# A change to a kernel

A Trainium2 kernel in raw Bass. Each change is traced through the code before it is run; then its result is given, and at the end why.

## The inputs

From the reference program:

~~~python
D_MODEL = 1024
BATCH = 1
SEQ = 1024
DEPTH = 1
DEC_BATCH = 8
DEC_SEQ = 1
PAST_LEN = 4096
PAGE_SIZE = 128
HEAD_DIM = 64
D_ATTN = D_MODEL // 2
N_HEADS = D_ATTN // HEAD_DIM
D_CONV = D_MODEL - D_ATTN
CONV_WIDTH = 3
WIN_KEYS = 128
DILATIONS = (1, 4, 16)
MAX_WINDOW = WIN_KEYS * max(DILATIONS)
N_GROUPS = 4
EXPERTS_PER_GROUP = 8
N_EXPERTS = N_GROUPS * EXPERTS_PER_GROUP
TOP_K = 2
D_EXPERT = D_MODEL // 2
MOE_BLOCK = 128
EPS = 1e-6
NEG = -1e30
kernel_name = 'hymba_dilated_shortconv_hmoe_step'
_drawn_inputs = setup_inputs
def setup_inputs(seed: int = 0) -> dict:
    key = jax.random.key(seed)
    ks = jax.random.split(key, 20)
    w_buf = min(MAX_WINDOW, PAST_LEN)
    def nrm(k, shape, scale):
        return jax.random.normal(k, shape, jnp.float32) * scale
    def gain(k, shape):
        return 1.0 + 0.01 * jax.random.normal(k, shape, jnp.float32)
    return {
        'x_prompt': nrm(ks[0], (BATCH, SEQ, D_MODEL), 1.0),
        'x_sample': nrm(ks[1], (DEC_BATCH, DEC_SEQ, D_MODEL), 1.0),
        'cache_k': nrm(ks[2], (DEPTH, DEC_BATCH, w_buf, N_HEADS, HEAD_DIM), 1.0),
        'cache_v': nrm(ks[3], (DEPTH, DEC_BATCH, w_buf, N_HEADS, HEAD_DIM), 1.0),
        'state_conv': nrm(ks[4], (DEPTH, DEC_BATCH, CONV_WIDTH - 1, D_CONV), 1.0),
        'norm_mix': gain(ks[5], (DEPTH, D_MODEL)),
        'w_in': nrm(ks[6], (DEPTH, D_MODEL, 3 * D_ATTN + 3 * D_CONV), D_MODEL ** -0.5),
        'conv_w': nrm(ks[7], (DEPTH, CONV_WIDTH, D_CONV), CONV_WIDTH ** -0.5),
        'norm_out_attn': gain(ks[8], (DEPTH, D_ATTN)),
        'norm_out_conv': gain(ks[9], (DEPTH, D_CONV)),
        'w_out': nrm(ks[10], (DEPTH, D_MODEL, D_MODEL), D_MODEL ** -0.5),
        'norm_ffn': gain(ks[11], (DEPTH, D_MODEL)),
        'w_router_group': nrm(ks[12], (DEPTH, D_MODEL, N_GROUPS), D_MODEL ** -0.5),
        'b_router_group': nrm(ks[13], (DEPTH, N_GROUPS), 0.01),
        'w_router_expert': nrm(ks[14], (DEPTH, D_MODEL, N_EXPERTS), D_MODEL ** -0.5),
        'b_router_expert': nrm(ks[15], (DEPTH, N_EXPERTS), 0.01),
        'w_gate': nrm(ks[16], (DEPTH, N_EXPERTS, D_MODEL, D_EXPERT), D_MODEL ** -0.5),
        'w_up': nrm(ks[17], (DEPTH, N_EXPERTS, D_MODEL, D_EXPERT), D_MODEL ** -0.5),
        'w_down': nrm(ks[18], (DEPTH, N_EXPERTS, D_EXPERT, D_MODEL), D_EXPERT ** -0.5),
        'norm_final': gain(ks[19], (D_MODEL,)),
    }
def setup_inputs(seed=0):
    import zlib
    import numpy as np
    out = dict(_drawn_inputs(seed))
    spreads = {}
    factors = {'norm_mix': 2.959,
     'norm_out_attn': 4.3,
     'norm_out_conv': 4.614,
     'norm_ffn': 3.223,
     'b_router_group': 8.0,
     'b_router_expert': 4.92,
     'norm_final': 5.648}
    for name, (base, spread) in spreads.items():
        noise = np.random.default_rng([zlib.crc32(name.encode()), seed]).standard_normal(out[name].shape)
        drawn = base * np.exp(spread * noise) if base else spread * noise
        out[name] = __import__('jax').numpy.asarray(drawn.astype(out[name].dtype))
    for name, factor in factors.items():
        out[name] = (out[name] * factor).astype(out[name].dtype)
    return out
~~~

## The kernel

This version passes the check below. Parts that the changes do not touch are left out, as marked.

~~~python
from contextlib import ExitStack
import numpy as np
import concourse.bass as bass
from concourse import mybir
F32 = mybir.dt.float32
F32R = mybir.dt.float32r
I32 = mybir.dt.int32
ALU = mybir.AluOpType
ACT = mybir.ActivationFunctionType
X = mybir.AxisListType.X
P = 128
D = 1024
KD = D // P
SEQ = 1024
NS = 8
NTOK = SEQ + NS
NT = SEQ // P + 1
NQ = SEQ // P
# ... lines 19 to 27 left out
CLS = P // STRIDE
# ... lines 29 to 31 left out
NE = 32
NGRP = 4
# ... lines 34 to 36 left out
HEAD = 64
TAIL = SLOTS - HEAD
QUART = 256
FIRST = NGRP
LAST = NGRP
EARLY = 4
MID = NE - FIRST
LIGHT = 9 + LAST
HEAVY = MID - LIGHT
MORE = -(-(NTOK + TAIL) // SLOTS) - 1
OVER = (2 * NTOK + LIGHT * TAIL) // SLOTS + 1
NCOL = FIRST + OVER
# ... lines 49 to 56 left out
def rows(t):
    return P if t < NQ else NS
KNOWN = NTOK - 2 * P
def token_row(t):
    return P * (t - 2) if t >= 2 else KNOWN + P * t
# ... lines 62 to 87 left out
def program(nc, a):
    with ExitStack() as ctx:
        def sb(name, shape, dt=F32):
            return ctx.enter_context(nc.sbuf_tensor(name, shape, dt))
        def sem(name):
            return ctx.enter_context(nc.semaphore(name))
        base = -(-nc.sbuf_base // 32) * 32
        def at(name, offset, shape, dt=F32):
            return nc.alloc_sbuf_tensor_at(name, [P] + list(shape), dt, offset=base + offset)[:]
# ... lines 97 to 104 left out
        XRES, WEI, TMP, END = 10112, 47104, 194560, 212832
        TENTH = 210784
# ... lines 107 to 117 left out
        gates = keep("gates", [2, NT])
        gidx = keep("gidx", [NCOL], I32)
        sidx = keep("sidx", [NCOL], I32)
# ... lines 121 to 126 left out
        ident, ramp = cst[:, 0:P], cst[:, P:2 * P]
        before, ones = cst[:, 2 * P:3 * P], cst[:, 3 * P:4 * P]
# ... lines 129 to 131 left out
        half_of, quarter_of = (cst[:, 4 * P + 2 * NT + i:4 * P + 2 * NT + i + 1] for i in (1, 2))
# ... lines 133 to 188 left out
        xres = at("xres", XRES, [NT, D])
# ... lines 190 to 242 left out
        def unit(i):
            return WEI + 16384 * i
        RING = (0, 6, 7, 2, 4, 1, 3, 5, None, 8)
        ring = [at(f"expert_w{i}", TENTH if u is None else unit(u), [2 * HALF]) for i, u in enumerate(RING)]
        def by_rows(w):
            return w.rearrange("p (k n) -> p k n", k=KD)
# ... lines 249 to 257 stand in the diff
        sidx_t = pack("sidx_tail", [NCOL], I32)
        gmid = pack("gidx_mid", [MID], I32)
        smid = pack("sidx_mid", [MID], I32)
        smid_t = pack("sidx_mid_tail", [MID], I32)
        emid = pack("expert_mid", [MID], I32)
        r_key = pack("r_load", [MID])
# ... lines 264 to 279 left out
        xg = pack("x_rows", [D])
        xg_first = at("x_rows_first", MISC, [D])
        xT = pack("xT", [KD, SLOTS])
        y_head = pack("y_halves", [D // 2])
        y_tail = pack("y_quarters", [QUART])
# ... lines 285 to 305 stand in the diff
        y_halves = y_d.rearrange("r (h c) -> (r h) c", h=2)
        y_quarters = y_d.rearrange("r (q c) -> (r q) c", q=4)
# ... lines 308 to 387 left out
        class Flow:
            def __init__(self, tag):
                self.rows_in = sem(f"{tag}_rows_in")
                self.sent = sem(f"{tag}_sent")
# ... lines 392 to 394 left out
                self.head_done = sem(f"{tag}_head_done")
# ... lines 396 to 399 left out
                self.tail_hid = sem(f"{tag}_tail_hid")
# ... lines 401 to 403 left out
                self.y_done = sem(f"{tag}_y_done")
                self.tail_out = sem(f"{tag}_tail_out")
                self.y_out = sem(f"{tag}_y_out")
                self.staged = sem(f"{tag}_staged")
                self.held = sem(f"{tag}_held")
        first = Flow("expert")
        landed = [sem(f"weights_in{i}") for i in range(len(RING))]
        more_in = sem("more_in")
        sorted_in = sem("experts_sorted")
# ... lines 413 to 424 stand in the diff
        fin_out = sem("fin_out")
        out_sent = [sem(f"out_sent{s}") for s in range(NO)]
# ... lines 427 to 470 left out
        def unload_queries(scale, i, n, ps):
            cols = columns_of("q", n)
# ... lines 473 to 543 left out
        rank_at = list(range(HEAVY, HEAVY + EARLY))
# ... lines 545 to 550 left out
        TAILS = tails[NE]
# ... lines 552 to 577 left out
        def _(sp):
# ... lines 579 to 639 left out
            for emptied, last in ((act_emptied, taken["act"]), (dve_emptied, taken["dve"])):
                sp.wait_ge(emptied, last)
# ... lines 642 to 649 left out
            for k in range(KD):
# ... lines 651 to 653 left out
                    sp.wait_ge(o_ready, 4)
                if k >= 4:
                    sp.wait_ge(wo_ready, k - 3)
                sp.dma_start(wo_raw[k % 4], a["w_out"][k * P:(k + 1) * P, :]).then_inc(wo_in[k % 4], 16)
            for c in range(NT):
                sp.dma_start(y_d[P * c:P * c + rows(c), :], a["zeros"][0:rows(c), :]).then_inc(y_cleared, 16)
            sp.wait_ge(pv_done, LAST_FAR)
            sp.dma_start(gffn, a["norm_ffn"].partition_broadcast(P)).then_inc(router_in, 16)
            sp.wait_ge(sample_held, 2)
            sp.dma_start(wr, a["w_router"]).then_inc(router_in, 16)
            sp.dma_start(gffn_k, a["gain_ffn"]).then_inc(router_in, 16)
            sp.dma_start(rbias, a["b_router"].partition_broadcast(P)).then_inc(router_in, 16)
            for t in turn[1:3] + turn[0:1] + turn[3:NT]:
# ... lines 667 to 670 left out
                src = a["x_prompt"][t * P:(t + 1) * P, :] if t < NQ else a["x_sample"]
                sp.dma_start(xres[0:rows(t), t, :], src).then_inc(xres_in[t], 16)
            def load_weights(i, of={}):
# ... lines 674 to 676 left out
                else:
                    if b not in of:
                        pick = rank_at[b - FIRST]
                        of[b] = sp.value_load(emid[0:1, pick:pick + 1], min_val=0, max_val=NE - 1)
                    where = bass.ds(of[b] * P, P)
                for h in range(2):
                    sp.dma_start(ring[i % len(RING)][:, h * HALF:(h + 1) * HALF],
                                 a[f"w_{kind}"][where, h * HALF:(h + 1) * HALF]).then_inc(landed[i % len(RING)], 16)
# ... lines 685 to 704 left out
            for i in range(len(RING), len(items)):
                kind, b = items[i - len(RING)]
                if kind == "down":
                    sp.wait_ge(first.y_done, b + 1)
                elif heavy[b]:
                    sp.wait_ge(first.tail_done, tails[b] + 1)
                else:
                    sp.wait_ge(first.head_done, b + 1)
                if items[i][1] == FIRST:
                    sp.wait_ge(sorted_in, 1)
# ... lines 715 to 734 stand in the diff
                    for kind, place in (("gate", 2), ("up", 3), ("down", 4)):
                        for h in range(2):
# ... lines 737 to 754 stand in the diff
            sp.wait_ge(kn_out, 16 * MA * 4)
        @block.tensor
        def _(pe):
            mm = nc.tensor.matmul
            pe.wait_ge(pool_step, 1)
            pe.wait_ge(norm_in, 16)
            for half in range(2):
                ins = mm(bank(4 + half), ones_row, gmix_row[:, half * 512:(half + 1) * 512], start=True, stop=True)
            ins.then_inc(gmix_spread, 1)
            pe.wait_ge(const_in, 16)
            def keep_clock(n, out, width):
                for _ in range(n):
                    mm(out[:, 0:width], ident, cst[:, 0:width], start=True, stop=True, skip_group_check=True)
            keep_clock(2, bank(6), 256)
            def proj(g):
# ... lines 770 to 789 left out
                else:
# ... lines 791 to 797 left out
                    cols = columns_of(kind, n)
# ... lines 799 to 931 left out
            def weigh_values(n):
# ... lines 933 to 952 left out
                for chunk in range(far_chunks(i)):
                    keys = far_keys(i, chunk)
                    probs = pt[n % 2][0:keys, 2 + chunk, :, :].rearrange("p (h e) q -> p h e q", h=2)
                    for c in range(STRIDE):
                        cols = slice(CLS * c, CLS * (c + 1))
# ... lines 958 to 1090 left out
            def turn_places():
# ... lines 1092 to 1095 left out
                ins.then_inc(placed_turned, 1)
# ... lines 1097 to 1133 left out
            def head_gate_up(f, n, gate, gate_in, up, up_in, uses, behind=None, warm=0):
# ... lines 1135 to 1149 left out
                ins.then_inc(f.head_done, 1)
            def tail_gate_up(f, m, gate, up):
                if not isinstance(m, int) or m > 0:
                    pe.wait_ge(f.tail_hid, m)
# ... lines 1154 to 1159 left out
            def turn_hidden(f, n, m):
# ... lines 1161 to 1163 left out
                pe.wait_ge(f.tail_hid, m + 1)
# ... lines 1165 to 1173 left out
            def tail_down(f, t, w, hT):
                if not isinstance(t, int) or t > 0:
                    pe.wait_ge(f.tail_out, 2 * t)
# ... lines 1177 to 1182 left out
            def down(f, n, t, w, w_in, uses, hT, between=None):
# ... lines 1184 to 1189 left out
                if not isinstance(n, int) or n > 0:
                    pe.wait_ge(f.y_out, 2 * n)
                for m in range(DE // P):
                    for half in range(2):
                        ins = mm(bank(2)[HEAD * half:HEAD * (half + 1), :], hT[:, m, 0:HEAD],
                                 w[:, m, half * 512:(half + 1) * 512], start=(m == 0), stop=(m == DE // P - 1),
                                 skip_group_check=True)
                ins.then_inc(f.y_done, 1)
# ... lines 1198 to 1212 left out
                turn_hidden(first, b, tails[b])
                turn_next_rows(b)
# ... lines 1215 to 1224 stand in the diff
                    down_of(b - 1, lambda: turn_next_rows(b))
                    if heavy[b]:
                        turn_hidden(first, b, tails[b])
                    else:
                        turn_hidden_head(first, b)
# ... lines 1230 to 1236 stand in the diff
                pe.wait_ge(first.y_out, 2 * NE)
                place_further()
                with pe.Fori(0, more, 1) as o:
                    n = pe.snap(o + NE)
                    loads = pe.snap(96 * o + 96)
                    t = pe.snap(o + TAILS)
# ... lines 1243 to 1245 left out
                    head_gate_up(first, n, gate, more_in, up, more_in, (loads, loads))
                    tail_gate_up(first, t, gate, up)
# ... lines 1248 to 1271 stand in the diff
            ps = group_psum(g)
            if kind == "k":
                return copy(kT[:, i, n * TC:(n + 1) * TC], ps[:, 0:TC])
            if kind == "rows":
                return copy(srow[:, i, :], ps[0:NS, :])
            if kind == "v":
                return copy(vT[i % 2][:, n * TC:(n + 1) * TC], ps[:, 0:TC])
            if kind == "vn":
                return copy(srow[:, 2, i * P:(i + 1) * P], ps[0:NS, 0:P])
        @block.scalar
        def _(act):
# ... lines 1283 to 1287 left out
            def square_sum(t):
# ... lines 1289 to 1291 left out
                nc.scalar.activation(std_x[0:w, t:t + 1], ssq_x[0:w, t:t + 1], ACT.Sqrt, bias=eps[0:w, :],
                                     scale=1.0 / D).then_inc(std_ready, 1)
            def upper_weights(t):
# ... lines 1295 to 1298 left out
                nc.scalar.copy(w_hi[t % 2], w_raw[t % 3]).then_inc(w_hi_ready, 1)
            def store_turned(turned, name, m, count, out):
                act.wait_ge(blocks_turned, count)
                for b in range(P // 32):
                    cols = slice(m * P + 32 * b, m * P + 32 * (b + 1))
# ... lines 1304 to 1312 left out
            for g, (kind, i, n) in enumerate(groups):
# ... lines 1314 to 1350 left out
                if tiles.index((kind, i)) == VALUES_AT + NS // 2 - 1:
                    act.wait_ge(spv_used, NS)
                    nc.scalar.copy(kv[:, 0, 0:NS * P], bank(4, 2)).then_inc(sample_copied, 1)
# ... lines 1354 to 1362 left out
            def copy_pT(n):
                if n >= 2:
                    act.wait_ge(pv_done, n - 1)
                for g in units_of(n, "act"):
                    keys, cols = unit_area(g)
                    act.wait_ge(pT_ready, g + 1)
                    nc.scalar.copy(pt[n % 2].rearrange("p s k q -> p s (k q)")[0:keys, units[g][1], 0:cols],
                                   unit_psum(g)[0:keys, 0:cols]).then_inc(pT_act, 1)
# ... lines 1371 to 1387 left out
            def hold_sample():
# ... lines 1389 to 1392 left out
                nc.scalar.copy(s_held[1], bank(SAMPLE_BANK)[:, P:512]).then_inc(sample_held, 1)
            def bring_sample():
# ... lines 1395 to 1397 left out
                nc.scalar.copy(bank(SAMPLE_BACK)[:, P:512], s_held[1]).then_inc(sample_held, 1)
            def roots_both():
                act.wait_ge(s_attn, 5)
                for p in range(2):
                    w = rows(turn[p])
                    cols = slice(2 * p, 2 * p + 2)
# ... lines 1404 to 1411 left out
            def squares(p, parts=(0, 1, 2, 3)):
# ... lines 1413 to 1423 left out
                cols = slice(t * P, t * P + w)
# ... lines 1425 to 1459 left out
            def root_ffn(p):
# ... lines 1461 to 1466 left out
                nc.scalar.activation(std_f[0:w, c:c + 1], ssq_f[0:w, c:c + 1], ACT.Sqrt, bias=eps[0:w, :],
                                     scale=1.0 / D).then_inc(std_f_ready, 1)
# ... lines 1469 to 1487 left out
            def copy_rows(f, n, slots=SLOTS):
                for half in range(2):
                    act.wait_ge(f.xT_ready, 2 * n + (half + 1))
                    turned = bank(4 + half).rearrange("p (k i r) -> p k r i", k=4, i=32)
                    nc.scalar.copy(xT[:, 4 * half:4 * half + 4, 0:slots].rearrange("p k (r i) -> p k r i", i=32),
                                   turned[:, :, 0:slots // 32, :]).then_inc(f.xT_done, 1)
            def silu_head(f, n):
                act.wait_ge(f.head_done, n + 1)
                if not isinstance(n, int) or n > 0:
                    act.wait_ge(f.head_hid, n)
                nc.scalar.activation(sg[0:HEAD, :], bank(0)[HEAD:P, :], ACT.Silu).then_inc(f.head_silu, 1)
            def silu_tail(f, t):
                act.wait_ge(f.tail_done, t + 1)
                if not isinstance(t, int) or t > 0:
                    act.wait_ge(f.tail_hid, t)
                nc.scalar.activation(sg[HEAD:P, 0:QUART], bank(1)[0:HEAD, 0:QUART], ACT.Silu).then_inc(f.tail_silu, 1)
# ... lines 1504 to 1512 stand in the diff
            nc.scalar.activation(r_g, r_g, ACT.Exp)
            nc.scalar.activation(r_v, r_v, ACT.Exp).then_inc(gexp_ready, 1)
            act.wait_ge(out_misc, 16 * 4)
            for b in range(NE):
# ... lines 1517 to 1523 stand in the diff
                    copy_tail_y(first, tails[b - 1])
                if b + 1 < NE:
                    copy_rows(first, b + 1, SLOTS if heavy[b + 1] else HEAD)
                if b >= 1:
# ... lines 1528 to 1541 stand in the diff
                    copy_rows(first, n)
                    silu_head(first, n)
# ... lines 1544 to 1565 stand in the diff
                    act.wait_ge(fin_out, i - 1)
                nc.scalar.activation(std_f[0:w, c:c + 1], ssq_f[0:w, c:c + 1], ACT.Sqrt, bias=eps[0:w, :],
                                     scale=1.0 / D).then_inc(fin_std, 1)
# ... lines 1569 to 1572 left out
        def _(dve):
# ... lines 1574 to 1603 left out
            def own_scores():
# ... lines 1605 to 1607 left out
                vec.tensor_tensor(sscore[0:NS, 3, :].rearrange("p (b h) -> p b h", b=NS),
                                  ssm.rearrange("p (b h) -> p b h", b=NS),
                                  own_sum.unsqueeze(1).broadcast_to([NS, NS, H]), ALU.add).then_inc(scored, 1)
            def conv(m):
# ... lines 1612 to 1621 left out
                vec.tensor_copy(uout[:, m, :], u[:, SEQ:NTOK + 2]).then_inc(u_ready, 1)
# ... lines 1623 to 1719 left out
            def copy_pT(n):
                if n >= 2:
                    dve.wait_ge(pv_done, n - 1)
                for g in units_of(n, "dve"):
                    keys, cols = unit_area(g)
                    dve.wait_ge(pT_ready, g + 1)
                    vec.tensor_copy(pt[n % 2].rearrange("p s k q -> p s (k q)")[0:keys, units[g][1], 0:cols],
                                    unit_psum(g)[0:keys, 0:cols]).then_inc(pT_dve, 1)
# ... lines 1728 to 1737 left out
            def lower_wo(k):
                dve.wait_ge(wo_hi_ready, k + 1)
                vec.scalar_tensor_tensor(out=wo_lo[:, :, k, :], in0=wo_raw[k % 4].rearrange("p (h n) -> p h n", h=2),
                                         scalar=gout[:, k:k + 1], in1=wo_hi[:, :, k, :].bitcast(F32), op0=ALU.mult,
                                         op1=ALU.subtract).then_inc(wo_ready, 1)
# ... lines 1743 to 1882 left out
            def rows_known(e):
                tab = bank(7)[:, e:e + 1]
                row, drop = r_row, r_tab2[:, 0:1]
# ... lines 1886 to 1890 left out
                vec.tensor_copy(gi_s, row).then_inc(routed, 1)
            def choose_rows(p, e):
# ... lines 1893 to 1898 left out
                vec.scalar_tensor_tensor(out=spread(chosen[p % 2][0:w, :]), in0=in_turn(ramp[0:w, :]),
                                         scalar=unchosen[p % 2][0:w, :],
                                         in1=in_turn(ranks_of(p)[0:w, e:e + 1].broadcast_to([w, P])),
                                         op0=ALU.add, op1=ALU.is_equal).then_inc(chosen_ready, 1)
            def slots_of(p):
# ... lines 1904 to 1919 left out
                for c in range(2):
                    vec.tensor_scalar(spread(hot_slot[c][0:w, :]), in_turn(ramp[0:w, :]), r_r[0:w, c, t:t + 1],
                                      r_val[0:w, c:c + 1], ALU.is_equal, ALU.mult).then_inc(hot_ready, 1)
# ... lines 1923 to 1936 left out
            vec.tensor_tensor(wr, wr, gffn_k.unsqueeze(2).broadcast_to([P, KD, NR]), ALU.mult).then_inc(wr_ready, 1)
# ... lines 1938 to 2006 left out
            def sort(ins):
                sort_steps[0] += 1
                ins.then_inc(sort_step, 1)
                dve.wait_ge(sort_step, sort_steps[0])
# ... lines 2011 to 2025 left out
            def sort_experts():
                dve.wait_ge(placed_turned, 1)
# ... lines 2028 to 2060 left out
            def destinations():
# ... lines 2062 to 2064 left out
                last = r_mid[:, 0:NGRP]
# ... lines 2066 to 2089 left out
                vec.tensor_copy(first_table(sidx), first_of_groups(r_tab[:, 1, :])).then_inc(sorted_in, 1)
# ... lines 2091 to 2106 left out
            def list_ends():
                step(vec.tensor_scalar(r_list[0:1, :], r_list[0:1, :], float(NE - 1), None, ALU.min))
                vec.tensor_copy(oexp[0:1, 0:OVER], r_list[0:1, :]).then_inc(end_step, 1)
# ... lines 2110 to 2118 left out
            def table_further():
# ... lines 2120 to 2164 left out
                over_step(vec.tensor_copy(gidx[:, FIRST:NCOL], o_tab[:, 0, :]))
                for part, (pieces, piece, idx) in enumerate(((2, half_of, sidx), (4, quarter_of, sidx_t))):
                    dests_of(bank(5 + part)[:, 0:OVER], o_tab[:, 1, :], o_tab2, over_step)
                    over_step(piece_of(o_tab[:, 0, :], o_tab[:, 1, :], pieces, piece))
                    over_step(vec.tensor_copy(idx[:, FIRST:NCOL], o_tab[:, 0, :]))
            def hidden_head(f, n):
# ... lines 2171 to 2173 left out
                vec.tensor_tensor(hid[0:HEAD, :], bank(0)[0:HEAD, :], sg[0:HEAD, :], ALU.mult).then_inc(f.head_hid, 1)
            def hidden_tail(f, t):
                dve.wait_ge(f.tail_silu, t + 1)
                vec.tensor_tensor(hid[HEAD:P, 0:QUART], bank(1)[HEAD:P, 0:QUART], sg[HEAD:P, 0:QUART], ALU.mult
                                  ).then_inc(f.tail_hid, 1)
            def copy_hidden(f, n, hT, slots=P):
                dve.wait_ge(f.hT_ready, n + 1)
                turned = bank(6).rearrange("p (m t) -> p m t", m=DE // P)
                vec.tensor_copy(hT[:, :, 0:slots], turned[:, :, 0:slots]).then_inc(f.hT_done, 1)
# ... lines 2183 to 2202 stand in the diff
                    copy_tail_y(first, tails[b - 1])
                early = b == 0 or heavy[b] and heavy[b - 1]
# ... lines 2205 to 2208 left out
                if b >= 1:
                    if 2 <= b < NE - 1:
                        dve.wait_ge(first.sent, 16 * (b - 1))
                    copy_head_y(first, b - 1, into)
                if not early:
                    copy_hidden(first, b, hT[b % 2], P if heavy[b] else HEAD)
# ... lines 2215 to 2219 left out
                if b == 2:
                    table_by_rank(smid, r_tab[:, 1, :])
# ... lines 2222 to 2232 left out
                    list_experts(0, OVER // 2)
                if b == 14:
# ... lines 2235 to 2259 stand in the diff
                    t = dve.snap(o + TAILS)
                    col = dve.snap(o + FIRST)
                    stage(si_s, sidx, col)
# ... lines 2263 to 2265 left out
                    hidden_tail(first, t)
                    dve.wait_ge(first.held, 2 * o + 1)
# ... lines 2268 to 2312 stand in the diff
                gp.indirect_dma_start(y_quarters, bass.IndirectOffsetOnAxis(ap=idx, axis=0), y_tail, None,
                                      bounds_check=8 * NTOK - 1, oob_is_err=False).then_inc(sent, 16)
# ... lines 2315 to 2320 left out
            gp.tensor_tensor(w_lo[0], w_raw[0], w_hi[0].bitcast(F32), ALU.subtract).then_inc(w_ready, 1)
            pool.wait_ge(x_in[NQ % NXT], 16 * (NQ // NXT) + 16)
            for n in range(2 * NS):
# ... lines 2324 to 2328 left out
                for r, d in enumerate(DIL):
# ... lines 2330 to 2342 left out
            def store_h2(p):
                t = turn[p]
                pool.wait_ge(h2_ready, p + 1)
                gp.dma_start(h2_d[token_row(t):token_row(t) + rows(t), :], h2[p % 2][0:rows(t), :]
# ... lines 2347 to 2359 left out
            pool.wait_ge(h2_out[1], 16 * 4)
            pool.wait_ge(routed, 2)
# ... lines 2362 to 2368 stand in the diff
                        pool.wait_ge(sorted_in, 3)
                    fetch(first, column_of_block(b + 1, gidx, gmid))
                if b == 2:
                    pool.wait_ge(y_cleared, 16 * NT)
                    pool.wait_ge(sorted_in, 2)
                if b == FIRST + 2:
                    pool.wait_ge(sorted_in, 5)
                if b >= 2:
                    n = b - 2
                    if heavy[n]:
# ... lines 2379 to 2391 stand in the diff
                with pool.Fori(0, more, 1) as o:
# ... lines 2393 to 2395 left out
                    pool.wait_ge(first.tail_out, 2 * o + (2 * TAILS + 2))
                    pool.wait_ge(first.y_out, 2 * o + (2 * NE + 2))
# ... lines 2398 to 2404 stand in the diff
    "y_prompt": (SEQ, D), "y_sample": (NS, D), "k_prompt": (SEQ, DA), "v_prompt": (SEQ, DA),
# ... lines 2406 to 2445 left out
~~~

## The check

Each version is built for the chip and then run in the instruction-level simulator with its race detector on. The run must end, and the outputs must be finite and agree with the reference within bounds. A version can fail by a data race, a semaphore race, a deadlock, NaN or inf, wrong values, a read of memory that it has not written, or a refusal by the build. The simulator fills memory that was never written with NaN and refuses most reads of bytes that still belong to an earlier tile. The race detector takes semaphore waits and drains, with what follows from them, as order. Queue order serves between TensorE's matmuls and transposes, except in the row-tile case below; on another engine it does not order a compute instruction's write after an earlier compute instruction's read, whatever the distance. It also counts as data races, when nothing orders them, two engines on one PSUM bank and 32-partition quadrant, reads included; two matmuls from different row tiles of one tiling mode into one bank and quadrant; and two Pool instructions in which different Q7 cores both read or both write the same 16 partitions, the cores being counted from each operand's start partition. A wait on an engine's compute instruction covers its earlier compute instructions. Most reads of SBUF or PSUM bytes last written under another tensor's name are refused, padding included.

## Change 1, to the kernel above

~~~diff
--- before.py
+++ after.py
@@ -249,9 +249,13 @@
         def by_hidden(w):
             return w.rearrange("p (m n) -> p m n", m=DE // P)
         gfin = at("gfin", unit(8), [D])
-        MIXED, MIXED_AT_ONCE = 6, 4
-        gate_diag = [at(f"gate_diag{k}", unit(8) + 4096 + 4 * P * k, [P]) for k in range(MIXED)]
-        fin_order = [6, 0, 7, 1, 2, 3, 4, 5, 8]
+        IN_PSUM, AT_ONCE = (0, 1, 4), 4
+        EARLY_SECOND, AHEAD_SECOND = 6, 4
+        added_at = [t for t in range(NT) if t not in IN_PSUM]
+        def first_by(t):
+            return 1 + NT + t + 1
+        def second_by(t):
+            return 1 + 2 * NT + t + 1
         pack = Pack(TMP + 12672, TENTH)
         r_count = pack("r_count", [NE])
         r_exc = pack("r_further_start", [NE])
@@ -285,21 +289,25 @@
         r_tab = pack("r_tab", [3, NE])
         hT = [pack("hT1", [DE // P, P])]
         pack = Pack(SROW, SROW + 12 * DA)
-        y_second_last = at("y_halves_second_last", unit(6), [D // 2])
+        y_last = at("y_last_two", unit(0), [D])
+        slot_to = [at(f"slot_to_token{t}", unit(0) + 4096 + 4 * P * t, [rows(t)]) for t in range(NT)]
         hid = pack("hid", [DE])
         sg = pack("silu_gate", [DE])
         hT = [pack("hT0", [DE // P, P])] + hT
-        NY, NO = 8, 4
-        yt = [at(f"y_tile{s}", unit((0, 3)[s // 4]) + 4096 * (s % 4), [D]) for s in range(NY)]
-        ot = [at(f"out_tile{s}", unit(5) + 4096 * s, [D]) for s in range(NO)]
+        NO = 4
+        yt = [at(f"y_tile{s}", unit((3, 5)[s // 4]) + 4096 * (s % 4), [D]) for s in range(NQ)] + [at("y_tile8", TENTH, [D])]
+        ot = [at(f"out_tile{s}", unit(7) + 4096 * s, [D]) for s in range(NO)]
         fjunk = at("fjunk", unit(8) + 8192, [D])
-        total_at = [unit(7) + 4096 * t for t in range(4)] + [unit(2) + 4096 * t for t in range(4)] + [unit(6) + 4096]
+        total_at = [unit(6) + 4096 * t for t in range(4)] + [TENTH + 4096 * t for t in range(1, 4)]
+        total_at += [unit(8) + 4096, unit(8) + 12288]
         totals = [at(f"total{t}", total_at[t], [D]) for t in range(NT)]
         psum = ctx.enter_context(nc.psum_tensor("psum", [P, 8 * 512], F32))
         def bank(b, n=1):
             return psum[:, 512 * b:512 * (b + n)]
         def mixed_in(t):
-            return bank(2 * (t % MIXED_AT_ONCE), 2)
+            return bank((4, 0, 6, 2)[t % AT_ONCE], 2)
+        def gates_along(t):
+            return bank((7, 3, 1)[t // 4])[:, P * (t % 4):P * (t % 4) + rows(t)]
         h2_d = nc.dram_tensor("h2_rows", [NTOK, D], F32, kind="Internal").ap()
         q_d = nc.dram_tensor("q_rows", [NS, DA], F32, kind="Internal").ap()
         y_d = nc.dram_tensor("y_rows", [2 * NTOK, D], F32, kind="Internal").ap()
@@ -413,12 +421,11 @@
         placed_in = sem("placed_in")
         placed_turned = sem("placed_turned")
         sort_step = sem("sort_step")
-        y_in = [sem(f"y_in{s}") for s in range(NY)]
+        y_in = [sem(f"y_in{s}") for s in range(NT)]
         y_cleared = sem("y_cleared")
         end_step = sem("end_step")
         back_in = sem("back_in")
         back_added = sem("back_added")
-        second_last_sent = sem("second_last_sent")
         fin_res = sem("fin_res")
         mixed = sem("mixed")
         fin_std = sem("fin_std")
@@ -715,20 +722,23 @@
                 load_weights(i)
             def load_y(t, c, landed):
                 row = c * NTOK + token_row(t)
-                sp.dma_start(yt[t % NY][0:rows(t), :], y_d[row:row + rows(t), :]).then_inc(landed, 16)
+                sp.dma_start(yt[t][0:rows(t), :], y_d[row:row + rows(t), :]).then_inc(landed, 16)
             sp.wait_ge(first.sent, 16 * (NE - LAST))
             sp.wait_ge(first.tail_sent, 16 * TAILS)
+            sp.wait_ge(first.head_done, NE - 2)
+            sp.wait_ge(first.y_done, NE - 3)
+            for t in range(NT):
+                load_y(t, 0, y_in[t])
+            sp.wait_ge(first.sent, 16 * (NE - 2))
+            for t in range(NT):
+                sp.wait_ge(end_step, first_by(t))
+                load_y(t, 1, y_in[t])
             sp.wait_ge(first.head_done, NE - 1)
-            for t in range(NY):
-                load_y(t, 0, y_in[t])
             sp.dma_start(gfin, a["norm_final"].partition_broadcast(P)).then_inc(norm_in, 16)
-            sp.wait_ge(end_step, 2)
-            load_y(NY, 0, y_in[0])
             sp.wait_ge(first.y_done, NE)
             sp.wait_ge(end_step, 1)
             more = sp.value_load(oexp[0:1, OVER:OVER + 1], min_val=0, max_val=OVER)
             with sp.If(more > 0):
-                sp.wait_ge(end_step, NT + 1)
                 with sp.Fori(0, more, 1) as o:
                     e = sp.value_load(oexp[0:1, bass.ds(o, 1)], min_val=0, max_val=NE - 1)
                     sp.wait_ge(first.y_done, o + NE)
@@ -737,18 +747,13 @@
                             sp.dma_start(ring[place][:, h * HALF:(h + 1) * HALF],
                                          a[f"w_{kind}"][bass.ds(e * P, P), h * HALF:(h + 1) * HALF]).then_inc(more_in, 16)
                 sp.wait_ge(all_sent, 1)
-                for t in range(NY):
+                sp.wait_ge(end_step, second_by(EARLY_SECOND - 1))
+                for t in range(NT):
+                    sp.wait_ge(y_in[t], 32)
                     load_y(t, 0, back_in)
-                sp.wait_ge(back_added, 1)
-                load_y(NY, 0, back_in)
                 sp.wait_ge(back_added, NT)
-            sp.wait_ge(first.sent, 16 * (NE - 1))
-            sp.wait_ge(second_last_sent, 16)
-            for t in fin_order[0:NY]:
-                sp.wait_ge(end_step, max(t, NY * (t == 0)) + 2)
-                load_y(t, 1, y_in[t])
-            sp.wait_ge(mixed, 1)
-            load_y(NY, 1, y_in[0])
+                for t in range(NT):
+                    load_y(t, 1, back_in)
             for o in range(NO):
                 sp.wait_ge(out_sent[o], 16 * len(range(o, NT, NO)))
             sp.wait_ge(out_misc, 16 * 4)
@@ -1215,10 +1220,21 @@
             def down_of(b, between=None):
                 down(first, b, tails[b] if heavy[b] else None, weights_of("down", b), *landing_of("down", b), hT[b % 2],
                      between)
+            def turn_gates():
+                pe.wait_ge(end_step, 1)
+                pe.wait_ge(first.tail_hid, TAILS)
+                pe.wait_ge(first.tail_out, 2 * TAILS)
+                for t in range(NT):
+                    w = rows(t)
+                    ins = mm(gates_along(t), gates[0:w, 1, t:t + 1].broadcast_to([w, P]), ident[0:w, 0:w],
+                             start=True, stop=True)
+                ins.then_inc(placed_turned, 1)
             gate_up(0)
             turn_both(0)
             gate_up(1)
             for b in range(1, NE):
+                if b == NE - 2:
+                    turn_gates()
                 if heavy[b] and heavy[b - 1]:
                     down_of(b - 1, lambda: turn_both(b))
                 else:
@@ -1230,7 +1246,6 @@
                 if b + 1 < NE:
                     gate_up(b + 1)
             down_of(NE - 1)
-            keep_clock(6, bank(0), 512)
             pe.wait_ge(end_step, 1)
             more = pe.value_load(oexp[0:1, OVER:OVER + 1], min_val=0, max_val=OVER)
             with pe.If(more > 0):
@@ -1248,24 +1263,28 @@
                     turn_hidden(first, n, t)
                     down(first, n, t, w, more_in, loads, hT[0])
                     pe.wait_ge(first.y_out, 2 * n + 2)
-                pe.wait_ge(back_added, NT)
-            pe.wait_ge(first.y_out, 2 * NE)
-            pe.wait_ge(end_step, NT + 1)
-            def mix_residual(k):
+                pe.wait_ge(back_added, NT + EARLY_SECOND)
+            def take_total(t):
+                pe.wait_ge(end_step, second_by(t))
                 for half in range(2):
                     cols = slice(half * 512, (half + 1) * 512)
-                    mm(mixed_in(k)[:, cols], ident, totals[k][:, cols], start=True, stop=False)
-            for k in range(MIXED_AT_ONCE):
-                mix_residual(k)
-            pe.wait_ge(end_step, NT + 1 + MIXED)
-            for k in range(MIXED):
-                if k >= MIXED_AT_ONCE:
-                    pe.wait_ge(fin_out, fin_order.index(k - MIXED_AT_ONCE) + 1)
-                    mix_residual(k)
-                pe.wait_ge(y_in[k], 48 if k == 0 else 32)
+                    mm(mixed_in(t)[0:rows(t), cols], ident[0:rows(t), 0:rows(t)], totals[t][0:rows(t), cols],
+                       start=True, stop=False)
+            pe.wait_ge(end_step, 1 + NT)
+            take_total(0)
+            take_total(1)
+            pe.wait_ge(first.y_out, 2 * NE)
+            for t in range(NT):
+                if t >= AT_ONCE:
+                    if t - AT_ONCE in IN_PSUM:
+                        pe.wait_ge(fin_out, t - AT_ONCE + 1)
+                    else:
+                        pe.wait_ge(fin_res, added_at.index(t - AT_ONCE) + 1)
+                    if t in IN_PSUM:
+                        take_total(t)
                 for half in range(2):
                     cols = slice(half * 512, (half + 1) * 512)
-                    ins = mm(mixed_in(k)[:, cols], gate_diag[k], yt[k][:, cols], start=False, stop=True)
+                    ins = mm(mixed_in(t)[0:rows(t), cols], slot_to[t], y_last[:, cols], start=(t not in IN_PSUM), stop=True)
                 ins.then_inc(mixed, 1)
         def unload_group(eng, copy, g):
             kind, i, n = groups[g]
@@ -1504,9 +1523,9 @@
             def copy_tail_y(f, t):
                 act.wait_ge(f.tail_y_done, t + 1)
                 nc.scalar.copy(y_tail[0:HEAD, :], bank(3)[0:HEAD, 0:QUART]).then_inc(f.tail_out, 1)
-            def copy_head_y(f, n, y_head=y_head):
+            def copy_head_y(f, n, into=y_head[0:HEAD, :]):
                 act.wait_ge(f.y_done, n + 1)
-                nc.scalar.copy(y_head[0:HEAD, :], bank(2)[0:HEAD, :]).then_inc(f.y_out, 1)
+                nc.scalar.copy(into, bank(2)[0:HEAD, :]).then_inc(f.y_out, 1)
             act.wait_ge(h2_out[1], 16 * 4)
             copy_rows(first, 0)
             act.wait_ge(gd_ready, 1)
@@ -1517,7 +1536,7 @@
                 silu_head(first, b)
                 if heavy[b]:
                     silu_tail(first, tails[b])
-                into = y_second_last if b == NE - 1 else y_head
+                into = y_last[HEAD:P, 0:512] if b == NE - 1 else y_head[0:HEAD, :]
                 if b >= 1 and heavy[b - 1]:
                     if 2 <= b < NE - 1:
                         act.wait_ge(first.tail_sent, 16 * tails[b - 1])
@@ -1528,14 +1547,12 @@
                     if 2 <= b < NE - 1:
                         act.wait_ge(first.sent, 16 * (b - 1))
                     copy_head_y(first, b - 1, into)
-            act.wait_ge(first.sent, 16 * (NE - 2))
-            copy_head_y(first, NE - 1)
+            copy_head_y(first, NE - 1, y_last[0:HEAD, 0:512])
             act.wait_ge(end_step, 1)
             more = act.value_load(oexp[0:1, OVER:OVER + 1], min_val=0, max_val=OVER)
             with act.If(more > 0):
-                act.wait_ge(first.sent, 16 * (NE - 1))
+                act.wait_ge(first.sent, 16 * (NE - 2))
                 act.wait_ge(first.tail_sent, 16 * TAILS)
-                act.wait_ge(second_last_sent, 16)
                 with act.Fori(0, more, 1) as o:
                     n = act.snap(o + NE)
                     t = act.snap(o + TAILS)
@@ -1544,22 +1561,22 @@
                     silu_tail(first, t)
                     copy_tail_y(first, t)
                     copy_head_y(first, n)
-                    act.wait_ge(first.sent, 16 * n)
+                    act.wait_ge(first.sent, 16 * o + 16 * (NE - 1))
                     act.wait_ge(first.tail_sent, 16 * t + 16)
             nc.scalar.activation(stat[0:1, 83:84], stat[0:1, 82:83], ACT.Sqrt)
             def store_out(i):
-                t = fin_order[i]
+                t = i
                 act.wait_ge(fin_out, i + 1)
                 dst = a["y_prompt"][P * t:P * (t + 1), :] if t < NQ else a["y_sample"]
                 nc.scalar.dma_start(dst, ot[i % NO][0:rows(t), :]).then_inc(out_sent[i % NO], 16)
-            for i, t in enumerate(fin_order):
-                w = rows(t)
+            for i in range(NT):
+                t, w = i, rows(i)
                 c = i % 2
-                if t < MIXED:
+                if t in IN_PSUM:
                     act.wait_ge(mixed, t + 1)
-                    total = mixed_in(t)
+                    total = mixed_in(t)[0:w, :]
                 else:
-                    act.wait_ge(fin_res, t - MIXED + 1)
+                    act.wait_ge(fin_res, added_at.index(t) + 1)
                     total = totals[t][0:w, :]
                 step(nc.scalar.activation(fjunk[0:w, :], total, ACT.Square, accum_out=ssq_f[0:w, c:c + 1]))
                 if i >= 2:
@@ -2183,20 +2200,52 @@
             def copy_tail_y(f, t):
                 dve.wait_ge(f.tail_y_done, t + 1)
                 vec.tensor_copy(y_tail[HEAD:P, :], bank(3)[HEAD:P, 0:QUART]).then_inc(f.tail_out, 1)
-            def copy_head_y(f, n, y_head=y_head):
+            def copy_head_y(f, n, into=y_head[HEAD:P, :]):
                 dve.wait_ge(f.y_done, n + 1)
-                vec.tensor_copy(y_head[HEAD:P, :], bank(2)[HEAD:P, :]).then_inc(f.y_out, 1)
+                vec.tensor_copy(into, bank(2)[HEAD:P, :]).then_inc(f.y_out, 1)
             def stage(dst, src, blk):
                 return vec.tensor_scalar(dst, src[:, bass.ds(blk, 1)], 0.0, None, ALU.add)
+            def place_slots():
+                to = r_key[:, 0:NT]
+                dest, even = r_key[:, NT:NT + 1], r_key[:, NT + 1:NT + 2]
+                last, second_last = rank_at[NE - 1 - FIRST], rank_at[NE - 2 - FIRST]
+                vec.tensor_copy(dest[0:HEAD, :], smid[0:HEAD, last:last + 1])
+                sort(vec.tensor_copy(dest[HEAD:P, :], smid[HEAD:P, second_last:second_last + 1]))
+                sort(vec.tensor_tensor(even, dest, half_of, ALU.subtract))
+                for t in range(NT):
+                    ins = vec.tensor_scalar(to[:, t:t + 1], even, 0.5, -float(NTOK + token_row(t)), ALU.mult, ALU.add)
+                sort(ins)
+                dve.wait_ge(placed_turned, 2)
+                for t in range(NT):
+                    vec.scalar_tensor_tensor(out=slot_to[t], in0=ramp[:, 0:rows(t)], scalar=to[:, t:t + 1],
+                                             in1=gates_along(t), op0=ALU.is_equal, op1=ALU.mult).then_inc(end_step, 1)
+            def add_choice(t, c):
+                w = rows(t)
+                total = totals[t][0:w, :]
+                return vec.scalar_tensor_tensor(out=total, in0=yt[t][0:w, :], scalar=gates[0:w, c, t:t + 1],
+                                                in1=total if c else xres[0:w, t, :], op0=ALU.mult, op1=ALU.add)
+            def add_first():
+                for t in range(NT):
+                    dve.wait_ge(y_in[t], 16)
+                    add_choice(t, 0).then_inc(end_step, 1)
+            def add_second(t):
+                dve.wait_ge(end_step, first_by(t))
+                dve.wait_ge(y_in[t], 32)
+                add_choice(t, 1).then_inc(end_step, 1)
             count_all()
             finish_gates()
             dve.wait_ge(out_misc, 16 * 4)
             vec.memset(hid[HEAD:P, QUART:DE], 0.0).then_inc(gates_ready, 1)
             for b in range(NE):
+                if b == NE - 1:
+                    place_slots()
+                    add_first()
+                    for t in range(AHEAD_SECOND):
+                        add_second(t)
                 hidden_head(first, b)
                 if heavy[b]:
                     hidden_tail(first, tails[b])
-                into = y_second_last if b == NE - 1 else y_head
+                into = y_last[HEAD:P, 512:D] if b == NE - 1 else y_head[HEAD:P, :]
                 if b >= 1 and heavy[b - 1]:
                     if 2 <= b < NE - 1:
                         dve.wait_ge(first.tail_sent, 16 * tails[b - 1])
@@ -2235,25 +2284,14 @@
                     list_experts(OVER // 2, OVER)
                 if b == 16:
                     list_ends()
-            def add_choice(t, c):
-                w = rows(t)
-                total = totals[t][0:w, :]
-                return vec.scalar_tensor_tensor(out=total, in0=yt[t % NY][0:w, :], scalar=gates[0:w, c, t:t + 1],
-                                                in1=total if c else xres[0:w, t, :], op0=ALU.mult, op1=ALU.add)
-            for t in range(NT):
-                dve.wait_ge(y_in[t % NY], 16 * (t // NY) + 16)
-                add_choice(t, 0).then_inc(end_step, 1)
-                if t == 3:
-                    dve.wait_ge(first.sent, 16 * (NE - 2))
-                    copy_head_y(first, NE - 1)
-            for k in range(MIXED):
-                vec.tensor_scalar(gate_diag[k], ident, gates[:, 1, k:k + 1], None, ALU.mult).then_inc(end_step, 1)
+            for t in range(AHEAD_SECOND, EARLY_SECOND):
+                add_second(t)
+            copy_head_y(first, NE - 1, y_last[0:HEAD, 512:D])
             dve.wait_ge(end_step, 1)
             more = dve.value_load(oexp[0:1, OVER:OVER + 1], min_val=0, max_val=OVER)
             with dve.If(more > 0):
-                dve.wait_ge(first.sent, 16 * (NE - 1))
+                dve.wait_ge(first.sent, 16 * (NE - 2))
                 dve.wait_ge(first.tail_sent, 16 * TAILS)
-                dve.wait_ge(second_last_sent, 16)
                 table_further()
                 with dve.Fori(0, more, 1) as o:
                     n = dve.snap(o + NE)
@@ -2268,45 +2306,49 @@
                     copy_hidden(first, n, hT[0])
                     copy_tail_y(first, t)
                     copy_head_y(first, n)
-                    dve.wait_ge(first.sent, 16 * n)
+                    dve.wait_ge(first.sent, 16 * o + 16 * (NE - 1))
                     dve.wait_ge(first.tail_sent, 16 * t + 16)
                     dve.wait_ge(first.held, 2 * o + 2)
-                dve.wait_ge(back_in, 16 * NY)
+                dve.wait_ge(back_in, 16 * NT)
                 for t in range(NT):
-                    if t == NY:
-                        dve.wait_ge(back_in, 16 * NT)
                     add_choice(t, 0).then_inc(back_added, 1)
                 dve.wait_ge(back_added, NT)
-            def add_experts(t):
-                dve.wait_ge(y_in[t % NY], 16 * (t // NY) + (48 if t % NY == 0 else 32))
-                add_choice(t, 1).then_inc(fin_res, 1)
+                dve.wait_ge(back_in, 32 * NT)
+                for t in range(EARLY_SECOND):
+                    add_choice(t, 1).then_inc(back_added, 1)
+                dve.wait_ge(back_added, NT + EARLY_SECOND)
+            def prepare(t):
+                w = rows(t)
+                if t >= EARLY_SECOND:
+                    add_second(t)
+                if t not in IN_PSUM:
+                    dve.wait_ge(mixed, t + 1)
+                    dve.wait_ge(end_step, second_by(t))
+                    vec.tensor_tensor(totals[t][0:w, :], mixed_in(t)[0:w, :], totals[t][0:w, :], ALU.add).then_inc(fin_res, 1)
             def finish(i):
-                t = fin_order[i]
-                w = rows(t)
+                t, w = i, rows(i)
                 c = i % 2
-                total = mixed_in(t) if t < MIXED else totals[t][0:w, :]
+                total = mixed_in(t)[0:w, :] if t in IN_PSUM else totals[t][0:w, :]
                 dve.wait_ge(fin_std, i + 1)
                 step(vec.reciprocal(rst_f[0:w, c:c + 1], std_f[0:w, c:c + 1]))
                 if i >= NO:
                     dve.wait_ge(out_sent[i % NO], 16 * (i // NO))
                 vec.scalar_tensor_tensor(out=ot[i % NO][0:w, :], in0=total, scalar=rst_f[0:w, c:c + 1],
                                          in1=gfin[0:w, :], op0=ALU.mult, op1=ALU.mult).then_inc(fin_out, 1)
-            dve.wait_ge(end_step, NT + 1)
             dve.wait_ge(norm_in, 32)
-            add_experts(MIXED)
-            for i, t in enumerate(fin_order):
+            prepare(0)
+            prepare(1)
+            for i in range(NT):
+                if i + 2 < NT:
+                    prepare(i + 2)
                 finish(i)
-                if t == MIXED:
-                    add_experts(MIXED + 1)
-                if t == MIXED - 2:
-                    add_experts(MIXED + 2)
         @block.gpsimd
         def _(pool):
             gp = nc.gpsimd
             def fetch(f, idx, xg=xg, known=NTOK):
                 gp.indirect_dma_start(xg, None, h2_d[0:known, :], bass.IndirectOffsetOnAxis(ap=idx, axis=0),
                                       bounds_check=known - 1, oob_is_err=False).then_inc(f.rows_in, 16)
-            def send_head(idx, sent, y_head=y_head):
+            def send_head(idx, sent):
                 gp.indirect_dma_start(y_halves, bass.IndirectOffsetOnAxis(ap=idx, axis=0), y_head, None,
                                       bounds_check=4 * NTOK - 1, oob_is_err=False).then_inc(sent, 16)
             def send_tail(idx, sent):
@@ -2362,7 +2404,7 @@
             def column_of_block(b, ends, mid):
                 c = b if fixed(b) else rank_at[b - FIRST]
                 return (ends if fixed(b) else mid)[:, c:c + 1]
-            for b in range(NE + 2):
+            for b in range(NE):
                 if b + 1 < NE:
                     pool.wait_ge(first.xT_ready, 2 * b + 2)
                     if b + 1 == FIRST:
@@ -2379,13 +2421,9 @@
                         pool.wait_ge(first.tail_out, 2 * tails[n] + 2)
                         send_tail(column_of_block(n, sidx_t, smid_t), first.tail_sent)
                     pool.wait_ge(first.y_out, 2 * n + 2)
-                    if n == NE - 2:
-                        send_head(column_of_block(n, sidx, smid), second_last_sent, y_second_last)
-                    else:
-                        send_head(column_of_block(n, sidx, smid), first.sent)
-            pool.wait_ge(first.sent, 16 * (NE - 1))
+                    send_head(column_of_block(n, sidx, smid), first.sent)
+            pool.wait_ge(first.sent, 16 * (NE - 2))
             pool.wait_ge(first.tail_sent, 16 * TAILS)
-            pool.wait_ge(second_last_sent, 16)
             pool.wait_ge(end_step, 1)
             more = pool.value_load(oexp[0:1, OVER:OVER + 1], min_val=0, max_val=OVER)
             with pool.If(more > 0):
@@ -2398,7 +2436,7 @@
                     hold(94)
                     send_tail(si_t, first.tail_sent)
                     send_head(si_s, first.sent)
-                    pool.wait_ge(first.sent, 16 * o + 16 * NE)
+                    pool.wait_ge(first.sent, 16 * o + 16 * (NE - 1))
                     pool.wait_ge(first.tail_sent, 16 * o + (16 * TAILS + 16))
             gp.memset(stat[0:1, 95:96], 0.0).then_inc(all_sent, 1)
 _OUT = {
~~~

### Trace

1. The diff, hunk by hunk.
 - `gate_diag` and `fin_order` go. `IN_PSUM`, `AT_ONCE`, `first_by`, `second_by` come.
 - Placement: `y_last` and `slot_to` in unit(0); `yt` in units 3, 5 and TENTH; `ot` in unit(7); `totals` in units 6, TENTH, 8. `mixed_in` pairs are (4,5), (0,1), (6,7), (2,3). `gates_along` uses banks 7, 3, 1.
 - `y_in` grows to NT; `second_last_sent` goes.
 - SP: `load_y` timing and the reload under `more`.
 - PE: `turn_gates`, `take_total`, the mixing loop.
 - ACT and DVE: `copy_head_y` targets, `place_slots`, `add_first`, `add_second`, `prepare`, `finish`.
 - Pool: blocks 30 and 31 are no longer sent.

2. Constants: NT=9, NE=32, LAST=4, FIRST=4. On `end_step`, `list_ends` gives 1, `place_slots` nine (10), `add_first` nine (19), `add_second` from 20. `first_by(t)` = 11+t and `second_by(t)` = 20+t, so both formulas agree with the issue order.

3. Which weights hold the reused units at the end? The list `items` is left out. An order of use g, u, then the previous block's down gives: 86 g29 in unit 3, 87 u29 in unit 5, 88 d28 in TENTH, 89 g30 in unit 8, 90 u30 in unit 0, 91 d29 in unit 6, 92 g31 in unit 7, 93 u31 in unit 2, 94 d30 in unit 4, 95 d31 in unit 1. The old placements fit it: `gfin` in unit 8 after `head_done` 31, `y_second_last` in unit 6 after `y_done` 31.

4. Are those weights finished with?
 - `yt`: `sp.wait_ge(first.head_done, NE - 2)` covers g29 and u29; `sp.wait_ge(first.y_done, NE - 3)` covers blocks 0 to 28, so d28.
 - `totals` 0–3 over d29 need `y_done` 30; the DVE took that in `copy_head_y(first, 29)` at b=30. Totals 4–6 sit over d28. Totals 7 and 8 sit over g30, finished before `hidden_head(first, 30)`.
 - `slot_to` over u30: same. `y_last` is written after block 31's SiLU or product. `ot` over g31: after `hidden_head(first, 31)`.
 - Overlap: `y_tile8` takes TENTH+0..4095 and totals 4–6 the next three pages. Unit 8 holds `gfin`, total 7, `fjunk`, total 8, at 0, 4096, 8192, 12288. `slot_to` ends below unit(0)+8704. These are disjoint.

5. Is every byte of `y_last` written? For n=30, ACT writes [64:128, 0:512] and DVE [64:128, 512:1024]. For n=31, ACT writes [0:64, 0:512], and DVE moves bank 2's partitions 64–127 into [0:64, 512:1024]. The partition move has the form of `sg[0:HEAD, :]` from `bank(0)[HEAD:P, :]`. PE waits `first.y_out` 64 before reading. Full cover.

6. Are the slots mapped rightly? `y_halves` row 2d+h is the destination and the upper partitions carry h=1. `dest - half_of` gives 2d, halved gives d, less `NTOK + token_row(t)` gives the token's place in tile t. A dropped slot is refused by `bounds_check=4 * NTOK - 1`, so on the high side d≥2064; the largest tile start is token_row(1)=904, and 2064-1032-904=128 is past ramp's 127 (ramp taken as 0 to 127; its fill is left out). A first-choice row gives a negative number and would be lost. The old code already loaded all c=0 rows after 28 sends, so the last four blocks carry second choices only.
 The column is `rank_at[27]` for partitions 0–63 and `rank_at[26]` above, matching `column_of_block` and `y_last`.

7. `place_slots` ordering. `dest` writes, `even`, and `to` are each followed by a `sort` wait before the next read. `r_key` has 28 columns, 11 used. `slot_to` has one PSUM input, `gates_along(t)`, beside SBUF `ramp`, which is legal: the Trainium skill's PSUM page limits a VectorE instruction to one tensor input from PSUM.

8. `turn_gates`: out is [128, w], the stationary operand a step-0 broadcast of gates, the moving one `ident`; the result is gate j in column j of every partition. `gates_along` of t=0–3 fills bank 7, 4–7 bank 3, 8 bank 1. Earlier readers: bank 1 by `tail_hid` TAILS, bank 3 by `tail_out` 2*TAILS, bank 7 by `end_step` 1 (the `list_ends` trip). Could this wait for itself? It would if block 29 or later were heavy. `LIGHT = 9 + LAST` suggests the last four are light; the `heavy` table is left out. `placed_turned` becomes 2, matching `dve.wait_ge(placed_turned, 2)`. During the DVE reads the remaining PE work is heads (0), downs (2), row turns (4,5), hidden turns (6). The bank of any `warm` matmuls is left out.

9. Does `add_first` at b=31 hang the DVE? SP needs `sent` 448, all tails, `head_done` 30, `y_done` 29. The DVE has passed `copy_head_y(first, 29)`, so PE is far enough. Pool sends n=27 at b=29, n=29 at b=31 with `y_out` 60, which needs only the copies up to block 29. `sent` 480 is then reachable with no help from block 31. Each c=1 load waits `first_by(t)`, so `yt[t]` is not overwritten early. No cycle.

10. Can `sent` 448 be met by a mixture? Send n follows `y_out` of n, whose copy waited `sent` 16*n, so sends finish one at a time. Block 30 and 31 copies skip that wait and need none, since `y_last` is a different buffer.

11. Mixing loop banks. `take_total(0)` writes 4,5 after PE's own wait for block 31's row copy; `take_total(1)` writes 0,1 after the gating and after `end_step` 10. t=2 writes 6,7: bank 6 was copied for the down, bank 7 freed by `end_step` 10. t=3 writes 2,3 behind `y_out` 64. Then t=4 waits `fin_out` 1, t=5 `fin_out` 2, t=6 `fin_res` 1, t=7 `fin_res` 2, t=8 `fin_out` 5. The first matmul of each group has start=True, and 0, 1, 4 accumulate on the total, as the skill's PSUM page requires.

12. DVE order against it: i=0 `prepare(2)` needs mixed 3, free. i=3 `prepare(5)` needs mixed 6, hence `fin_out` 2, done at i=1. i=4 `prepare(6)` needs `fin_res` 1. i=6 `prepare(8)` needs mixed 9, hence `fin_out` 5, done at i=4. ACT reads `mixed_in(t)` before `fin_std`, DVE after it, so the same bank is never read at once. Closed.

13. With `more` > 0: weights go to ring 2, 3, 4 = units 7, 2, 4, clear of live totals and `yt`. The sent counts become 16*o+16*31 on ACT, DVE and Pool, matching 30 sends plus o+1. The reload waits `second_by(5)` and each `y_in[t]` 32; c=1 follows `back_added` 9. DVE re-adds six, PE waits 15, and 6–8 are added in `prepare`. Rows of blocks 30 and 31 stay zero in `y_d`, and the matmul adds them once.

14. Weighing. No fault followed from printed lines. The riskiest new access is `turn_gates` writing banks 7, 3, 1 in the middle of the block loop; `pe.wait_ge(first.tail_hid, TAILS)`, `pe.wait_ge(first.tail_out, 2 * TAILS)` and `end_step` close it. What remains rests on the omitted `heavy` order and warm-up banks. The forecast is a pass.

Verdict before the run: it passes the check (chance of passing: 80 in 100).

### Result

The version produced NaN or inf.

~~~text
NonfiniteError: y_rows has 16384 nan elements, 12.5%
~~~

## Trying a fix

The message names `y_rows`, the DRAM tensor behind `y_d`. 16384 at 12.5% means an access of 131072 elements, one 128-by-1024 tile, with 16 rows' worth NaN. The `y_cleared` loop zeroes rows 0 to 1031 only, the first choices. Before the change, c=1 loads followed every send. Now `load_y(t, 1, y_in[t])` follows `first.sent` 480, and Pool's `range(NE)` never sends blocks 30 and 31. Their tokens' second-choice rows, at 1032 and above, are therefore never written; step 13 wrongly took them as zero. The repair must make these rows zero before any send, so that `add_second` adds nothing and the `y_last` matmul supplies them once. Clearing there also serves second choices in further blocks and the c=1 reload under `more`.

~~~diff
--- before.py
+++ after.py
@@ -664,5 +664,6 @@
                 sp.dma_start(wo_raw[k % 4], a["w_out"][k * P:(k + 1) * P, :]).then_inc(wo_in[k % 4], 16)
             for c in range(NT):
-                sp.dma_start(y_d[P * c:P * c + rows(c), :], a["zeros"][0:rows(c), :]).then_inc(y_cleared, 16)
+                for top in (P * c, NTOK + P * c):
+                    sp.dma_start(y_d[top:top + rows(c), :], a["zeros"][0:rows(c), :]).then_inc(y_cleared, 16)
             sp.wait_ge(pv_done, LAST_FAR)
             sp.dma_start(gffn, a["norm_ffn"].partition_broadcast(P)).then_inc(router_in, 16)
@@ -2412,5 +2413,5 @@
                     fetch(first, column_of_block(b + 1, gidx, gmid))
                 if b == 2:
-                    pool.wait_ge(y_cleared, 16 * NT)
+                    pool.wait_ge(y_cleared, 32 * NT)
                     pool.wait_ge(sorted_in, 2)
                 if b == FIRST + 2:
~~~

All 2064 rows are zeroed by eighteen disjoint transfers, and Pool waits for the full count of 288 before its first scatter, so no zero can land over a result. An early c=1 load then finds results or zeros. No SBUF is added. The remaining risk is a fault that the NaN stop hid: a race on banks 7, 3 or 1 with left-out warm-up matmuls, or a wrong value in the slot mapping. A pass is more likely than not. Chance of passing: 77 in 100.

The patched version passed the check.

The pass confirms that uncleared second-choice rows caused the NaN, and it shows no fault behind it; the patched version was not run on a chip. The patch cures the fault: blocks 30 and 31 then reach the totals through the matmul alone. It gives up no part of the change, but adds nine zero transfers, and Pool's first send waits for 288. Whether the run took the `more` > 0 path is not shown.

## Why change 1 failed

A whole-tile load needs each of its rows written by a send or a clear. The change replaced `range(NE + 2)` by `range(NE)` and drew the c=1 loads ahead of any further blocks. Before it, `first.sent`, `first.tail_sent`, `second_last_sent` and, with `more` > 0, `all_sent` put all sends first. By the code a chip would be harmed as well: leftover DRAM contents times the gate would be added to the total.

The trace in hindsight. Step 13 went wrong with "Rows of blocks 30 and 31 stay zero in `y_d`". Setting the printed loop `for c in range(NT)`, whose last row is 1031, beside `row = c * NTOK + token_row(t)` would have shown that a c=1 load reads no cleared row. Step 14's "No fault followed from printed lines" was therefore false too: the clearing loop, the shortened send loop and the loads are all printed.

Step 9 examined the c=1 loads only for hangs and for reuse of `yt[t]`, not for who had written the DRAM rows. Step 6 even concluded that the last four blocks carry second choices, which places the unsent rows of blocks 30 and 31 in the half that is not cleared.

To carry over. When a change drops some scatters or moves a whole-tile load ahead of them, check that every row the load reads is written before it, by a clearing write or by a send that the load waits for, in each half of the DRAM tensor.
